# A change to a kernel

A Trainium2 kernel in raw Bass. Each change is traced through the code before it is run; then its result is given, and at the end why.

## The inputs

From the reference program:

~~~python
D_MODEL = 1024
BATCH = 1
SEQ = 256
DEPTH = 2
N_MIXERS = 2
N_LRU_LAYERS = (DEPTH + 1) // 2
N_POOL_LAYERS = DEPTH // 2
D_FF = 11 * D_MODEL // 4
D_RNN = 5 * D_MODEL // 4
LRU_HEADS = 16
LRU_HEAD_DIM = D_RNN // LRU_HEADS
CONV_WIDTH = 4
LRU_C = 8.0
POOL_WINDOWS = (2, 4, 8, 16)
POOL_GROUPS = len(POOL_WINDOWS)
POOL_GROUP_DIM = D_MODEL // POOL_GROUPS
PLE_DIM = 256
RMS_EPS = 1e-6
DA_HEADS = 4
DA_QK_DIM = 64
DA_V_DIM = 2 * DA_QK_DIM
DA_QK_WIDTH = DA_HEADS * 2 * DA_QK_DIM
DA_WIDTH = DA_HEADS * DA_V_DIM
ROPE_THETA = 500000.0
ROT_DIM = DA_QK_DIM // 4
Q_BLOCK = 128
HG_HEADS = 4
HG_K_DIM = 128
HG_V_DIM = 128
HG_K_WIDTH = HG_HEADS * HG_K_DIM
HG_V_WIDTH = HG_HEADS * HG_V_DIM
HG_CHUNK = 64
FFN_HIDDEN = -(-8 * D_MODEL // (3 * 256)) * 256
NORM_EPS = 1e-6
IN_SIZES = (DA_QK_WIDTH, DA_QK_WIDTH, DA_WIDTH,
            HG_K_WIDTH, HG_K_WIDTH, HG_K_WIDTH, HG_V_WIDTH, HG_V_WIDTH,
            D_MODEL, D_MODEL)
IN_WIDTH = sum(IN_SIZES)
def setup_inputs(seed=0):
    out = dict(first_inputs(seed))
    for name, value in second_inputs(seed + 1).items():
        if name != "x":
            out[name + "_2"] = value
    return out
def setup_inputs(seed=0):
    import zlib
    import numpy as np
    out = dict(_drawn_inputs(seed))
    spreads = {}
    factors = {'lru_b_a': 24.319,
     'lru_b_x': 8.0,
     'da_norm_2': 4.692,
     'hg_norm_2': 7.232,
     'ffn_norm_2': 2.906,
     'final_norm_2': 8.271}
    for name, (base, spread) in spreads.items():
        noise = np.random.default_rng([zlib.crc32(name.encode()), seed]).standard_normal(out[name].shape)
        drawn = base * np.exp(spread * noise) if base else spread * noise
        out[name] = __import__('jax').numpy.asarray(drawn.astype(out[name].dtype))
    for name, factor in factors.items():
        out[name] = (out[name] * factor).astype(out[name].dtype)
    return out
~~~

## The kernel

This version passes the check below. Parts that the changes do not touch are left out, as marked.

~~~python
from contextlib import ExitStack
import numpy as np
import concourse.bass as bass
from concourse import mybir
F32 = mybir.dt.float32
F32R = mybir.dt.float32r
I32 = mybir.dt.int32
U8 = mybir.dt.uint8
ALU = mybir.AluOpType
ACT = mybir.ActivationFunctionType
AX_X = mybir.AxisListType.X
P = 128
S = 256
T = S // P
D = 1024
# ... lines 16 to 19 left out
HD = 80
GT = 5
EPS = 1e-6
BW = 2048
FC = 256
CH = F // FC
RAW = 3
RING = 3
# ... lines 28 to 57 left out
SQUARES, TURNER = 22016, 22528
# ... lines 59 to 70 left out
def build(nc, a, out):
# ... lines 72 to 74 left out
    def sem(name):
        return ctx.enter_context(nc.semaphore(name))
    with ctx:
        raw = sb("raw", [P, RAW, BW])
        hi = sb("hi", [P, RING, BW], F32R)
        lo = sb("lo", [P, RING, BW], F32R)
# ... lines 81 to 85 left out
        gain = sb("gain", [P, D])
# ... lines 87 to 95 left out
        eps = sb("eps", [P, 2])
# ... lines 97 to 102 left out
        psD = ctx.enter_context(nc.psum_tensor("psD", [P, 4, 512], F32))
# ... lines 104 to 110 left out
        xn = view(XN, T, D)
# ... lines 112 to 114 left out
        squares = view(SQUARES, 512).bitcast(mybir.dt.bfloat16).rearrange("p (c d) -> p c d", c=2)
# ... lines 116 to 118 left out
        hi_ready, lo_ready, block_used = sem("hi_ready"), sem("lo_ready"), sem("block_used")
# ... lines 120 to 126 left out
        h_ready, ssq_ready, mean_ready, rms_ready = sem("h_ready"), sem("ssq_ready"), sem("mean_ready"), sem("rms_ready")
# ... lines 128 to 152 left out
        w_turned, wT_ready, att_done, att_rows = sem("w_turned"), sem("wT_ready"), sem("att_done"), sem("att_rows")
        att_square, att_sum, att_rms, att_ready = sem("att_square"), sem("att_sum"), sem("att_rms"), sem("att_ready")
        lam_in, lam_exp = sem("lam_in"), sem("lam_exp")
        merged, rows_done = sem("merged"), sem("rows_done")
# ... lines 157 to 162 stand in the diff
            return w[e * D // 2:(e + 1) * D // 2, c * FC:(c + 2) * FC].rearrange("(k p) f -> p k f", p=P)
        def rows(w, c):
            return w[c * 2 * P:(c + 1) * 2 * P, :].rearrange("(k p) n -> p k n", p=P)
        def raw_of(n):
# ... lines 167 to 173 left out
        for i in range(2):
            plan += [("norm", a["ffn1_norm"][i]), ("ffn", a["ffn1_w_gate"][i], a["ffn1_w_up"][i], a["ffn1_w_down"][i], 0.5)]
            plan += [("norm", a["mix_norm"][i]), ("lru",)] if i == 0 else [("pool", a["mix_norm"][i])]
            plan += [("norm", a["ffn2_norm"][i]), ("ffn", a["ffn2_w_gate"][i], a["ffn2_w_up"][i], a["ffn2_w_down"][i], 0.5)]
            plan += [("ple", a["ple_norm"][i], i)]
        for l in range(2):
            plan += [("renorm", a["attn_norm_2"][0], a["final_norm"])] if l == 0 else [("norm", a["attn_norm_2"][1])]
            plan += [("mix", l)]
            plan += [("norm", a["ffn_norm_2"][l]), ("ffn", a["w_gate_2"][l], a["w_up_2"][l], a["w_down_2"][l], 1.0)]
        plan += [("rescale", a["final_norm_2"])]
        BLOCKS = {"norm": 0, "renorm": 0, "rescale": 0, "ffn": 3 * CH, "lru": 2 * R // FC + R // (2 * P), "pool": 1, "ple": KT // 2 + 1,
                  "mix": 6 * D // FC + 8}
# ... lines 186 to 191 left out
        row_gains = [s[-1] for s in plan if s[0] in ("renorm", "rescale")]
        BY_ROWS = [(0, 0), (0, 1), (1, 0), (1, 1)]
        BY_COLUMNS = [(0, 0), (1, 0), (0, 1), (1, 1)]
        def by_columns(nxt):
            return nxt[0] in ("norm", "renorm", "ple")
# ... lines 197 to 199 left out
        gain_cols = slice(0, 1), slice(1, len(gains))
# ... lines 201 to 213 left out
        def _(sp):
# ... lines 215 to 230 left out
            for stage, nxt in zip(plan, plan[1:] + [("end",)]):
                kind = stage[0]
                if kind == "ffn":
# ... lines 234 to 272 left out
            sp.dma_start(out[0, P:2 * P, 512:D], h[:, 1, 512:D]).then_inc(stored, 16)
            sp.wait_ge(stored, 16 * 3)
        @block.gpsimd
        def _(pool):
# ... lines 277 to 279 left out
            for i, v in enumerate((a["lru_conv_b"], a["lru_b_a"], a["lru_b_x"], a["lru_a_param"])):
# ... lines 281 to 285 left out
            for i, g in enumerate(gains[1:]):
# ... lines 287 to 292 left out
            for m, w in enumerate((a["lru_w_a"][0], a["lru_w_x"][0])):
                for head, row, tile, part, cnt in head_pieces():
                    col = head * HD - (tile - 1) * P
                    for g in range(2):
                        pool.dma_start(band[part:part + cnt, m, g, tile, col:col + HD],
                                       w[8 * g + head, row:row + cnt, :]).then_inc(band_loaded, 16)
            if row_gains:
                pool.dma_start(gain[:], row_gains[0].rearrange("(o d) -> o d", o=1).broadcast_to([P, D])).then_inc(gain_loaded, 16)
            rescaled = updates = 0
            for stage, nxt in zip(plan, plan[1:] + [("end",)]):
                kind = stage[0]
                if kind == "renorm":
                    pool.wait_ge(gain_loaded, 16 * (rescaled + 1))
                    for i, (t, c) in enumerate(BY_COLUMNS):
                        pool.wait_ge(h_ready, 2 * T * updates + i + 1)
                        cs = slice(512 * c, 512 * (c + 1))
                        pool.tensor_tensor(xn[:, t, cs], h[:, t, cs], gain[:, cs], ALU.mult).then_inc(hg_ready, 1)
                    rescaled += 1
                    if rescaled < len(row_gains):
                        pool.wait_ge(hg_ready, 2 * T * rescaled)
                        pool.dma_start(gain[:], row_gains[rescaled].rearrange("(o d) -> o d", o=1).broadcast_to([P, D])).then_inc(gain_loaded, 16)
                if kind == "pool":
                    pool.wait_ge(pool_loaded, 48)
                    pool.tensor_tensor(view(POOL_B, D), view(POOL_B, D), view(POOL_S, D), ALU.mult).then_inc(rows_biased, 1)
                if kind in ("ffn", "lru", "pool", "ple", "mix", "renorm", "rescale"):
                    updates += 1
                if kind == "lru":
                    pool.wait_ge(h_ready, 2 * T * (updates + 1))
                    pool.dma_start(view(POOL_M, T, 4, S), a["c_pool"]).then_inc(pool_loaded, 16)
                    pool.dma_start(view(POOL_B, D), a["pool_b"].broadcast_to([P, D])).then_inc(pool_loaded, 16)
                    pool.dma_start(view(POOL_S, D), a["pool_scale"].broadcast_to([P, D])).then_inc(pool_loaded, 16)
                if kind == "lru" or kind == "ple" and stage[2] == 0:
                    i = 0 if kind == "lru" else 1
                    pool.wait_ge(h_ready, 2 * T * (updates + 1))
                    pool.dma_start(view(PTOK, T, S), a["p"][i].rearrange("b (t p) d -> p (b t) d", p=P)).then_inc(p_loaded, 16)
                if kind == "lru" or kind == "mix" and stage[1] == 0:
                    l = 0 if kind == "lru" else 1
                    pool.wait_ge(h_ready, 2 * T * (updates + 1))
# ... lines 331 to 333 left out
        def rows_of(ps, t, c, k0=0, k1=4):
            return (ps[:, 0:P * (k1 - k0)].rearrange("p (k s) -> p k s", k=k1 - k0),
                    (slice(4 * c + k0, 4 * c + k1), slice(t * P, (t + 1) * P)))
# ... lines 337 to 340 left out
        merge_pieces = [rows_of(psA[:, 2 * t + c, :], t, c) for t, c in BY_ROWS]
        pool_pieces = [(psA[:, q, :].rearrange("p (k s) -> p k s", k=2), (slice(2 * q, 2 * q + 2), slice(0, S))) for q in range(4)]
        def ple_piece():
            return psA[:, 1, :].rearrange("p (k s) -> p k s", k=2), (slice(8, 10), slice(0, S))
# ... lines 345 to 350 stand in the diff
        def halves(v, m):
            return v.rearrange("p (n e m) -> p n e m", e=2, m=m)
        def span(v):
            return v.rearrange("p a b -> p (a b)")
        @block.scalar
        def _(act):
            st = {"split": 0, "norm": 0, "updates": 0, "piece": 0, "ffn": 0, "step": 0, "rows": 0, "turned": 0, "gate": None, "gain": 0, "rstd": 0, "renorm": 0}
            def step(ins):
                ins.then_inc(act_step, 1)
                st["step"] += 1
            def settle():
                act.wait_ge(act_step, st["step"])
            def split(n_at, n):
                if isinstance(n_at, int):
# ... lines 365 to 368 left out
                    if n >= RING:
                        act.wait_ge(block_used, n - RING + 1)
                else:
                    act.wait_ge(raw_landed[n % RAW], 32 * n_at + landed_at(n))
                    act.wait_ge(block_used, 6 * n_at + (n - RING + 1))
                if n == POOL_AT:
                    act.wait_ge(pool_scaled, 1)
                act.activation(hi[:, n % RING, :], raw_of(n), ACT.Copy).then_inc(hi_ready, 1)
            def split_first():
                cs = slice(BW // 2, BW)
                act.wait_ge(raw_landed[0], 16)
                act.activation(hi[:, 0, cs], raw[:, 0, cs], ACT.Copy).then_inc(hi_ready, 1)
# ... lines 381 to 387 left out
            def piece(src, to, turns=True, nth=None):
# ... lines 389 to 392 left out
                x_hi = prod_hi[:, to] if isinstance(to, int) else xTh[:, to[0], to[1]]
                if nth is None:
                    last = act.activation(x_hi, src, ACT.Copy)
                else:
                    act.wait_ge(gains_ready, 3 if nth == RENORM else min(nth + 1, 2))
                    for j in range(src.shape[1]):
                        last = act.activation(x_hi[:, j, :], src[:, j, :], ACT.Copy, scale=gain_col[:, nth, to[0].start + j:to[0].start + j + 1])
                last.then_inc(xTh_ready, 1)
            def norm_rows(parts, n_next, early=None):
# ... lines 402 to 412 left out
                    gate(1, 1)
                piece(*parts[2], nth=st["gain"])
                if early:
                    early()
# ... lines 417 to 428 stand in the diff
                            act.wait_ge(h_ready, 2 * T * st["updates"] + 2 * t + c + 1)
                        act.activation(squares[:, c, :], h[:, t, half_of[c]], ACT.Square, accum_out=col(SSQ + 2 * t + c)).then_inc(ssq_ready, 1)
# ... lines 431 to 439 stand in the diff
                    st["renorm"] = 0
                    act.wait_ge(hg_ready, 2 * T)
                    for t, c in BY_ROWS:
                        if (t, c) == (1, 0):
                            act.wait_ge(ssq2_ready, 2)
                        act.activation(squares[:, c, :], xn[:, t, half_of[c]], ACT.Square, accum_out=col(SSQ2 + 2 * t + c)).then_inc(ssq2_ready, 1)
                    act.wait_ge(sum2_ready, 1)
                    act.activation(stat[:, ROOT2:ROOT2 + 2], stat[:, SUM2:SUM2 + 2], ACT.Sqrt, bias=eps[:, 0:1], scale=1.0 / D).then_inc(rms2_ready, 1)
# ... lines 448 to 450 left out
            act.activation(col(SPARE), eps[:, 1:2], ACT.Copy)
            n = 0
            def constants(part):
                if part == 0:
                    act.wait_ge(cpos_exp, 1)
                    act.activation(cpos[:, 1, :], cpos[:, 0, :], ACT.Exp, scale=-1.0).then_inc(cpos_exp, 1)
                if part == 1:
                    act.wait_ge(angles_ready, 1)
                    act.activation(rope[:, 0, :, :], rope[:, 4, :, :], ACT.Sin).then_inc(rope_ready, 1)
                    act.activation(rope[:, 1, :, :], rope[:, 5, :, :], ACT.Sin).then_inc(rope_ready, 1)
                if part == 2:
                    act.wait_ge(lb_in, 1)
                    act.activation(lbt[:, 6, :, :], lbt[:, 2, :, :], ACT.Sigmoid, scale=-1.0).then_inc(lb_out, 1)
                if part == 3:
                    act.activation(lbt[:, 4, :, :], lbt[:, 3, :, :], ACT.Exp, scale=-1.0).then_inc(lb_out, 1)
                if part == 4:
                    act.wait_ge(lb_out, 2)
                    act.activation(lbt[:, 5, :, :], lbt[:, 4, :, :], ACT.Ln, bias=eps[:, 1:2]).then_inc(lb_out, 1)
            for stage, nxt in zip(plan, plan[1:] + [("end",)]):
                kind = stage[0]
                if kind in ("norm", "renorm"):
                    norm_rows(norm_pieces if n else first_pieces, n + 1, None if n else split_first)
                    if kind == "renorm":
# ... lines 474 to 480 stand in the diff
                    act.wait_ge(last_scaled, 1)
                    act.dma_start(out[0, P:2 * P, 0:512], xn[:, 1, half_of[0]]).then_inc(stored, 16)
                    st["updates"] += 1
                if kind == "pool":
                    norm_stats()
# ... lines 486 to 491 left out
                    st["updates"] += 1
                if kind == "ffn":
                    def gate_half(used):
                        act.wait_ge(block_used, used)
                        act.activation(gate_l, psA[:, 0:2, S:2 * S], ACT.Copy).then_inc(gate_l_ready, 1)
                    def up_half(used):
                        act.wait_ge(block_used, used)
                        act.activation(up_l, psA[:, 2:4, S:2 * S], ACT.Copy).then_inc(up_l_ready, 1)
                    def silu(c_at, c):
                        act.wait_ge(z_ready, c_at + 1)
                        act.activation(sil[:, c % 2, :], sil[:, c % 2, :], ACT.Silu).then_inc(silu_ready, 1)
# ... lines 503 to 505 left out
                    c0 = st["ffn"] * CH
                    split_to(n)
                    gate_half(n + 1)
                    norm_stats(late=True)
                    n += 1
                    up_half(n + 1)
# ... lines 512 to 519 stand in the diff
                    prod_high(c0, 0)
                    n += 1
                    split_to(n)
                    silu(c0 + 1, 1)
                    up_half(n + 1)
# ... lines 525 to 530 stand in the diff
                            split(j, n + b + AHEAD)
                            if b % 3 == 0:
                                gate_half(6 * j + (n + b + 1))
                            if b % 3 == 1:
                                silu(2 * j + (c0 + 2 + b // 3), b // 3)
# ... lines 536 to 540 left out
                    for b in range(4):
# ... lines 542 to 550 left out
                        if b == 2 and nxt[0] == "ple":
                            piece(*ple_piece())
                        n += 1
                    st["ffn"] += 1
                    st["rows"] += 3
                    st["updates"] += 1
                if kind == "lru":
# ... lines 558 to 560 left out
                    def recurrent_gates(g):
                        for ft in range(g * GT, (g + 1) * GT):
                            act.wait_ge(gates_done, ft + 1)
                            act.activation(r[:, ft, :], psD[:, ft % 4, 0:S], ACT.Sigmoid, bias=lru_c[:, 1, ft:ft + 1]).then_inc(gates_ready, 1)
                            act.activation(ig[:, ft, :], psD[:, ft % 4, S:2 * S], ACT.Sigmoid, bias=lru_c[:, 2, ft:ft + 1]).then_inc(gates_ready, 1)
                    def half_tanh(g):
                        act.wait_ge(cpos_ready, 2)
                        act.wait_ge(gates_ready, 2 * GT * (g + 1))
                        for ft in range(g * GT, (g + 1) * GT):
                            act.activation(th[:, ft, :], r[:, ft, :], ACT.Tanh, scale=cpos[:, 4, ft:ft + 1]).then_inc(tanh_ready, 1)
                    def recurrent_decay(g):
                        act.wait_ge(tanh_ready, GT * (g + 1))
                        for ft in range(g * GT, (g + 1) * GT):
                            act.activation(r[:, ft, :], r[:, ft, :], ACT.Exp, scale=cpos[:, 5, ft:ft + 1]).then_inc(decay_ready, 1)
                        v = th[:, g * GT:(g + 1) * GT, :]
                        act.activation(v, v, ACT.Sqrt).then_inc(mult_ready, 1)
# ... lines 577 to 580 left out
                    for i in range(2 * half):
                        split_to(n)
                        if i == 0:
                            norm_stats(late=True)
# ... lines 585 to 602 left out
                    act.wait_ge(block_used, n)
# ... lines 604 to 612 left out
                if kind == "ple":
# ... lines 614 to 624 left out
                    def gate(t, c, n=n, rows_=st["rows"], rstd=st["rstd"]):
                        act.wait_ge(rstd_ready, rstd)
                        if (t, c) == (1, 1):
                            act.wait_ge(block_used, n)
                        else:
                            act.wait_ge(rows_done, rows_ - 3 + 2 * c + t + 1)
                        act.activation(view(SIG, T, D)[:, t, half_of[c]], psD[:, 2 * t + c, :], ACT.Sigmoid, scale=col(RSTD + t)).then_inc(sig_ready, 1)
                    st["gate"] = gate
                    st["updates"] += 1
                if kind == "mix":
# ... lines 635 to 643 left out
                    def logarithm(ds):
                        settle()
                        act.activation(tmp2[:, ds], tmp2[:, ds], ACT.Ln, bias=eps[:, 1:2]).then_inc(soft_ready, 1)
# ... lines 647 to 664 left out
                    def level(i):
                        act.wait_ge(decay_in, NL * l + i + 1)
                        if i == 0:
# ... lines 668 to 670 left out
                            for c in range(HEADS):
                                act.activation(ek[:, c, 0, :], f[:, c, 0, :], ACT.Exp, bias=f[:, c, 0, P - 1:P], scale=-1.0).then_inc(decay_out, 1)
                                act.activation(ek[:, c, 1, :], b[:, c, 1, :], ACT.Exp, bias=b[:, c, 1, 0:1], scale=-1.0).then_inc(decay_out, 1)
# ... lines 674 to 678 left out
                    def exponentials(u):
# ... lines 680 to 683 left out
                        for e in range(4):
                            ps = psA[:, 2 + e // 2, (e % 2) * S:(e % 2 + 1) * S]
                            act.activation(prob[:, e, :], ps, ACT.Exp, bias=stat[:, 48 + e:49 + e], scale=0.125,
                                           accum_out=stat[:, 56 + e:57 + e]).then_inc(exp_ready, 1)
# ... lines 688 to 693 left out
                    for i, (c, first) in enumerate(PROJ):
# ... lines 695 to 703 left out
                        if i == A0 + 4 + 2 * (UNITS - 1):
                            act.wait_ge(att_rows, UNITS * (l + 1))
                            act.activation(tmp_att, view(ATT, T * 512), ACT.Square).then_inc(att_square, 1)
# ... lines 707 to 714 left out
                        if i == A0 + 5 + 2 * (UNITS - 1):
                            act.wait_ge(att_sum, l + 1)
                            act.activation(stat[:, 24:32], stat[:, 16:24], ACT.Sqrt, bias=eps[:, 0:1], scale=1.0 / P).then_inc(att_rms, 1)
# ... lines 718 to 736 left out
                        if i >= QUERY and i % 2:
# ... lines 738 to 743 left out
                            for t in range(T):
                                if t == 0:
                                    act.wait_ge(tokens_done, (NP - QUERY) // 2 * l + (i - QUERY) // 2 + 1)
                                else:
                                    act.wait_ge(block_used, n)
                                act.activation(to[:, t, :], psA[:, t, :], fn, scale=col((FACTOR if fn == ACT.Tanh else RSTD) + t)).then_inc(proj_evac, 1)
# ... lines 750 to 758 left out
                    act.activation(tmp2[:, 0:T * 512], span(psD[:, 0:2, :]), ACT.Square).then_inc(rec_square, 1)
                    act.wait_ge(rec_sum, l + 1)
                    act.activation(stat[:, 24:32], stat[:, 16:24], ACT.Sqrt, bias=eps[:, 0:1], scale=1.0 / P).then_inc(rec_rms, 1)
# ... lines 762 to 774 left out
                    st["updates"] += 1
        @block.vector
        def _(dve):
            st = {"split": 0, "norm": 0, "updates": 0, "piece": 0, "ffn": 0, "step": 0, "rows": 0, "update": None, "early": 2, "gain": 0, "rescaled": 0, "updated": 0, "renorm": 0, "between": None}
            def step(ins):
                ins.then_inc(dve_step, 1)
                st["step"] += 1
            def settle():
                dve.wait_ge(dve_step, st["step"])
            def split(n_at, n):
                dve.wait_ge(hi_ready, n_at if n_at is not None else n + 1)
                dve.tensor_tensor(lo[:, n % RING, :], raw_of(n), hi[:, n % RING, :].bitcast(F32), ALU.subtract).then_inc(lo_ready, 1)
# ... lines 787 to 792 left out
            def split_first(c):
                cs = slice(c * BW // 2, (c + 1) * BW // 2)
                dve.wait_ge((first_hi, hi_ready)[c], 1)
                dve.tensor_tensor(lo[:, 0, cs], raw[:, 0, cs], hi[:, 0, cs].bitcast(F32), ALU.subtract).then_inc((first_lo, lo_ready)[c], 1)
                st["split"] = c
            def first_high():
                cs = slice(0, BW // 2)
                dve.wait_ge(first_landed, 16)
                dve.tensor_copy(hi[:, 0, cs], raw[:, 0, cs]).then_inc(first_hi, 1)
            def piece(src, to, nth=None):
                st["piece"] += 1
                dve.wait_ge(xTh_ready, st["piece"])
                x_hi, x_lo = (prod_hi[:, to], prod_lo[:, to]) if isinstance(to, int) else (xTh[:, to[0], to[1]], xTl[:, to[0], to[1]])
                if nth is None:
                    last = dve.tensor_tensor(x_lo, src, x_hi.bitcast(F32), ALU.subtract)
                else:
                    for j in range(src.shape[1]):
                        g = gain_col[:, nth, to[0].start + j:to[0].start + j + 1]
                        last = dve.scalar_tensor_tensor(x_lo[:, j, :], src[:, j, :], g, x_hi[:, j, :].bitcast(F32), ALU.mult, ALU.subtract)
                last.then_inc(xT_ready, 1)
            def inverse_root(count, width, mean, root, v, inv, t_):
                at = lambda c: stat[:, c:c + width]
                step(dve.tensor_scalar(at(v), at(mean), 1.0 / count, EPS, ALU.mult, ALU.add))
                step(dve.reciprocal(at(inv), at(root)))
# ... lines 817 to 825 left out
            def summed(t, c, n, columns):
                if (t, c) == (0, 0):
                    st["rows"] += 3
                if (t, c) == (1, 1):
                    dve.wait_ge(block_used, n)
                elif columns:
# ... lines 832 to 842 stand in the diff
                step(dve.scalar_tensor_tensor(col(STEP + t), col(INV + t), col(MEAN + t), col(INV + t), ALU.mult, ALU.mult))
                step(dve.tensor_scalar(col(NEG + t), col(INV + t), -0.5, None, ALU.mult))
                settle()
                step(dve.scalar_tensor_tensor(col(RSTD + t), col(STEP + t), -3.0, col(NEG + t), ALU.add, ALU.mult))
                settle()
            def norm_pieces_of(parts, early=None):
                update = st["update"]
                st["norm"] += 1
                st["updated"] = 0
                update(0, 0).then_inc(h_ready, 1)
                update(1, 0).then_inc(h_ready, 1)
# ... lines 854 to 860 left out
                update(0, 1).then_inc(h_ready, 1)
# ... lines 862 to 864 left out
                update(1, 1).then_inc(h_ready, 1)
# ... lines 866 to 872 left out
            def norm_stats(factor=None, row=True):
                for t in range(T):
                    root(t)
                if st["renorm"]:
                    st["renorm"] = 0
                    two = lambda c: stat[:, c:c + 2]
                    step(dve.tensor_copy(two(RSTD1), two(RSTD)))
                    dve.wait_ge(ssq2_ready, 2 * T)
                    pairs = stat[:, SSQ2:SSQ2 + 2 * T].rearrange("p (t c) -> p t c", c=2)
                    step(dve.tensor_reduce(two(SUM2), pairs, AX_X, ALU.add))
                    settle()
                    step(dve.tensor_tensor(two(SUM2), two(SUM2), two(RSTD), ALU.mult))
                    settle()
                    step(dve.tensor_tensor(two(SUM2), two(SUM2), two(RSTD), ALU.mult))
                    settle()
                    dve.memset(stat[:, 14:15], 0.0).then_inc(sum2_ready, 1)
                    dve.wait_ge(rms2_ready, 1)
                    inverse_root(D, 2, SUM2, ROOT2, V2, INV2, STEP2)
                    step(dve.tensor_tensor(two(RSTD), two(RSTD), two(INV2), ALU.mult))
                    settle()
                if factor is not None:
                    step(dve.tensor_scalar(stat[:, FACTOR:FACTOR + 2], stat[:, RSTD:RSTD + 2], factor, None, ALU.mult))
                    settle()
                dve.memset(stat[:, 15:16], 0.0).then_inc(rstd_ready, 1)
                if row:
                    for t in range(T):
                        diagonal_of(t).then_inc(turner_ready, 1)
            def rescale_rows():
                for t, c in BY_ROWS:
                    dve.tensor_scalar(h[:, t, half_of[c]], xn[:, t, half_of[c]], col(RSTD1 + t), None, ALU.mult).then_inc(h_ready, 1)
# ... lines 903 to 949 left out
            dve.memset(eps[:, 0:1], EPS).then_inc(eps_ready, 1)
            dve.memset(eps[:, 1:2], 1.0).then_inc(eps_ready, 1)
            step(dve.memset(one_row[:], 1.0))
            def constants(part):
# ... lines 954 to 1024 left out
            def loaded(t, c):
                dve.wait_ge(x_loaded[2 * c + t], 16)
                return dve.memset(col(SPARE + 1 + 2 * t + c), 0.0)
            st["update"] = loaded
            n = 0
            for stage, nxt in zip(plan, plan[1:] + [("end",)]):
                kind = stage[0]
                if kind in ("norm", "renorm"):
                    norm_pieces_of(norm_pieces if n else first_pieces, None if n else split_first)
                    if kind == "renorm":
                        st["renorm"] = 1
                        st["rescaled"] += 1
                        st["updates"] += 1
                if kind == "rescale":
                    update = st["update"]
                    st["norm"] += 1
                    dve.wait_ge(gain_loaded, 32)
                    halves_ = [(t, c) for t in range(T) for c in range(2)]
                    for t, c in halves_[:st["early"]]:
                        update(t, c).then_inc(h_ready, 1)
                    root(0)
# ... lines 1046 to 1058 stand in the diff
                    st["updates"] += 1
                if kind == "pool":
                    windows = view(POOL_M, T, 4, S)
                    def windows_of(t):
                        if t == 0:
                            dve.wait_ge(pool_loaded, 48)
                        v = windows[:, t, :, t * P:S]
                        return dve.tensor_scalar(v, v, col(RSTD + t), None, ALU.mult)
                    def biased(t, c):
                        dve.wait_ge(h_ready, 2 * T * st["updates"] + 2 * t + c + 1)
                        dve.wait_ge(rows_biased, 1)
                        dve.tensor_tensor(xn[:, t, half_of[c]], h[:, t, half_of[c]], view(POOL_B, D)[:, half_of[c]], ALU.add).then_inc(row_biased, 1)
                    st["norm"] += 1
                    for t, c in BY_ROWS[:3]:
                        st["update"](t, c).then_inc(h_ready, 1)
                    root(0)
                    windows_of(0).then_inc(turner_ready, 1)
                    st["update"](1, 1).then_inc(h_ready, 1)
                    biased(0, 0)
                    root(1)
# ... lines 1079 to 1091 left out
                    st["update"], st["early"], st["between"] = pooled, 3, n
                    st["updates"] += 1
                if kind == "ffn":
# ... lines 1095 to 1111 left out
                    c0 = st["ffn"] * CH
                    split_to(n)
                    gate_sum(c0, 0)
                    norm_stats(factor=stage[4])
                    n += 1
                    up_sum(c0, 0)
                    if st["ffn"] == 0:
                        constants(0)
# ... lines 1120 to 1122 left out
                    if st["ffn"] == 0:
# ... lines 1124 to 1136 left out
                    if st["ffn"] in (0, 1, 4):
                        constants({0: 1, 1: 2, 4: 3}[st["ffn"]])
                    if st["ffn"] in (3, 4):
                        mix_lambda_in(st["ffn"] - 3)
# ... lines 1141 to 1152 left out
                    for b in range(4):
                        if b < 2:
                            split_to(n)
                        if b == 0:
                            gate_sum(c0 + CH - 1, CH - 1)
                            scaled_gate(c0 + CH - 1, CH - 1)
                            if nxt[0] == "pool":
# ... lines 1160 to 1163 left out
                        if b == 2 and nxt[0] == "ple":
                            piece(*ple_piece())
                        if b == 2:
                            split_to(n)
                        n += 1
# ... lines 1169 to 1174 stand in the diff
                if kind == "lru":
                    half = R // FC
                    xb, xc = view(L_XB, RT, S + 3), view(L_XC, RT, S)
                    r, ig, th = view(L_R, RT, S), view(L_IG, RT, S), view(L_XB, RT, S)
# ... lines 1179 to 1181 left out
                    def evacuate(i):
                        dve.wait_ge(block_used, n + 1)
# ... lines 1184 to 1204 left out
                    def recur(g):
                        gs = slice(g * GT, (g + 1) * GT)
# ... lines 1207 to 1213 left out
                        if g == 1:
                            split_to(n + 1)
                            dve.wait_ge(block_used, n + 2)
# ... lines 1217 to 1221 left out
                    def outputs(c0, c1):
                        for c in range(c0, c1):
                            fts = slice(2 * c, 2 * c + 2)
                            dve.tensor_tensor(xc[:, fts, :], ig[:, fts, :], gelu[:, fts, :], ALU.mult).then_inc(y_ready, 1)
                    for i in range(2 * half):
                        split_to(n)
                        if i == 0:
                            norm_stats()
# ... lines 1230 to 1278 left out
                if kind == "mix":
# ... lines 1280 to 1286 left out
                    def take_forget(i):
                        dve.wait_ge(block_used, n)
# ... lines 1289 to 1295 left out
                    def take_query(i):
                        dve.wait_ge(block_used, n)
# ... lines 1298 to 1484 left out
                    dve.wait_ge(block_used, n - 2)
# ... lines 1486 to 1510 left out
        def _(pe):
            st = {"norm": 0, "piece": 0, "ffn": 0, "updates": 0, "row": 0, "turns": None, "turn_late": False}
            def features(n_at, n, to, fresh=False):
                w_hi = hi[:, n % RING, :].rearrange("p (k f) -> p k f", f=FC)
                w_lo = lo[:, n % RING, :].rearrange("p (k f) -> p k f", f=FC)
# ... lines 1516 to 1557 left out
                last.then_inc(block_used, 1)
            def feature_pairs(n_at, n, bank, fresh=False, between=None):
                w_hi = hi[:, n % RING, :].rearrange("p (k f) -> p k f", f=FC)
                w_lo = lo[:, n % RING, :].rearrange("p (k f) -> p k f", f=FC)
# ... lines 1562 to 1631 left out
                last.then_inc(block_used, 1)
            def tokens_first(n_at, n, bank_free):
                w_hi = hi[:, n % RING, :].rearrange("p (k f) -> p k f", f=512)
                w_lo = lo[:, n % RING, :].rearrange("p (k f) -> p k f", f=512)
# ... lines 1636 to 1645 left out
                last.then_inc(block_used, 1)
            def tokens_last(n_at, n, between=None):
                w_hi = hi[:, n % RING, :].rearrange("p (k f) -> p k f", f=512)
                w_lo = lo[:, n % RING, :].rearrange("p (k f) -> p k f", f=512)
                pe.wait_ge(hi_ready, n_at)
                for t in range(T):
                    for k in range(KT // 2):
                        for x in (xTh, xTl):
                            pe.matmul(psA[:, t, :], x[:, KT // 2 + k, t * P:(t + 1) * P], w_hi[:, k, :], start=False, stop=False)
                    if t == 0:
                        pe.wait_ge(lo_ready, n_at)
                    for k in range(KT // 2):
                        last = pe.matmul(psA[:, t, :], xTh[:, KT // 2 + k, t * P:(t + 1) * P], w_lo[:, k, :], start=False, stop=(k == KT // 2 - 1))
                    last.then_inc((tokens_done, block_used)[t], 1)
                    if t == 0 and between:
                        between()
            def share(n, x_hi, x_lo, to, t, cs, first, final, terms=(0, 1, 2)):
                w_hi = hi[:, n % RING, :].rearrange("p (k f) -> p k f", f=D)
                w_lo = lo[:, n % RING, :].rearrange("p (k f) -> p k f", f=D)
                ts = slice(t * P, (t + 1) * P)
                for k in range(2):
                    for e in terms:
                        x, w = ((x_hi, w_hi), (x_lo, w_hi), (x_hi, w_lo))[e]
                        for c in cs:
# ... lines 1670 to 1672 left out
            def contract(n_at, n, x_hi, x_lo, to, first=False, final=False):
                pe.wait_ge(hi_ready, n_at)
                for t in range(T):
                    share(n, x_hi, x_lo, to, t, (0, 1), first, False, (0, 1))
                pe.wait_ge(lo_ready, n_at)
                for t in range(T):
                    last = share(n, x_hi, x_lo, to, t, (0, 1), False, final, (2,))
                last.then_inc(block_used, 1)
            def contract_last(n, x, y, to, first=False, y_ready_at=None, nxt=None, late=False, between=None):
                if nxt and by_columns(nxt):
                    st["turns"] = turns_of(nxt, 2 * T * (st["updates"] + 1))
                    if late:
# ... lines 1685 to 1697 left out
                    if late:
                        share(n, *x, to, 1, (1,), first, False).then_inc(block_used, 1)
# ... lines 1700 to 1702 left out
                    share(n + 1, *y, to, 1, (1,), False, True).then_inc(block_used, 1)
                    if late:
# ... lines 1705 to 1712 left out
                if y_ready_at is not None:
                    pe.wait_ge(prod_lo_ready, y_ready_at)
                share(n + 1, *y, to, 0, (0, 1), False, True).then_inc(rows_done, 2)
                share(n + 1, *y, to, 1, (0,), False, True).then_inc(rows_done, 1)
# ... lines 1717 to 1723 stand in the diff
                st["piece"] += k
                pe.wait_ge(xT_ready, st["piece"])
            def xTh_pieces(k):
                pe.wait_ge(xTh_ready, st["piece"] + k)
            def turn(to, rows_, k, t):
                return pe.transpose(to, rows_[:, t, k * P:(k + 1) * P], ident[:])
            def turns_of(nxt, ready):
                parts = ple_pieces if nxt[0] == "ple" else first_pieces if ready is None else norm_pieces
                def turns(i):
                    if ready is None:
                        pe.wait_ge(x_loaded[i], 16)
                    else:
                        pe.wait_ge(h_ready, ready + i + 1)
# ... lines 1737 to 1761 left out
            for stage, nxt in zip(plan, plan[1:] + [("end",)]):
# ... lines 1763 to 1770 left out
                if kind == "pool":
                    windows = view(POOL_M, T, 4, S)
                    st["norm"] += 1
                    for t in range(T):
                        pe.wait_ge(h_ready, 2 * T * st["updates"] + 2 * (t + 1))
# ... lines 1776 to 1783 left out
                    w_hi, w_lo = (v[:, n % RING, :].rearrange("p (k f) -> p k f", f=FC) for v in (hi, lo))
                    st["turns"] = turns_of(nxt, 2 * T * (st["updates"] + 1))
                    for t, c in BY_COLUMNS:
# ... lines 1787 to 1797 left out
                        last.then_inc(block_used if (t, c) == (1, 1) else rows_done, 1)
# ... lines 1799 to 1802 left out
                if kind == "ffn":
# ... lines 1804 to 1836 left out
                    if nxt[0] == "ple":
                        pe.wait_ge(gate_summed, c0 + CH)
                        pe.wait_ge(p_loaded, 16 * (nxt[2] + 1))
# ... lines 1840 to 1884 left out
                if kind == "ple":
# ... lines 1886 to 1889 left out
                    share(n, *xT_rows(KT), psA, 1, (0, 1), True, True).then_inc(block_used, 1)
# ... lines 1891 to 1899 left out
                if kind == "mix":
# ... lines 1901 to 1928 left out
                    def scores(u):
# ... lines 1930 to 1933 left out
                        for e in range(2):
                            cs = slice(64 * e, 64 * e + 64)
# ... lines 1936 to 2014 left out
                    share(n, prod_hi[:, 1], prod_lo[:, 1], psA, 1, (0, 1), False, True).then_inc(block_used, 1)
# ... lines 2016 to 2032 left out
                    share(n, *xT_rows(0), psD, 1, (0, 1), True, False).then_inc(block_used, 1)
# ... lines 2034 to 2075 left out
~~~

## The check

Each version is built for the chip and then run in the instruction-level simulator with its race detector on. The run must end, and the outputs must be finite and agree with the reference within bounds. A version can fail by a data race, a semaphore race, a deadlock, NaN or inf, wrong values, a read of memory that it has not written, or a refusal by the build. The simulator fills memory that was never written with NaN and refuses most reads of bytes that still belong to an earlier tile.

## Change 1, to the kernel above

~~~diff
--- before.py
+++ after.py
@@ -157,6 +157,7 @@
         pool_scaled, row_biased = sem("pool_scaled"), sem("row_biased")
         row_scaled, last_scaled = sem("row_scaled"), sem("last_scaled")
         stored = sem("stored")
+        half_done, half_ready, half_square, half_mean = sem("half_done"), sem("half_ready"), sem("half_square"), sem("half_mean")
         def columns(w, c, n=FC):
             return w[:, c * n:(c + 1) * n].rearrange("(k p) f -> p k f", p=P)
         def half_rows(w, c, e):
@@ -345,6 +346,7 @@
         rec_pieces = [(psD[:, c, :].rearrange("p (k s) -> p k s", k=2), (slice(4 + 2 * c, 6 + 2 * c), slice(0, S))) for c in range(2)]
         att_pieces = [(psA[:, 2 + c, :].rearrange("p (k s) -> p k s", k=2), c) for c in range(2)]
         SSQ, MEAN_A, ROOT, MEAN, INV, STEP, NEG, RSTD, SPARE = 0, 4, 6, 96, 98, 100, 102, 104, 106
+        SSQ_HALF, MEAN_HALF = 110, 111
         SSQ2, SUM2, ROOT2, V2, INV2, STEP2, RSTD1, FACTOR = 112, 116, 118, 120, 122, 124, 126, 128
         half_of = (slice(0, 512), slice(512, D))
         col = lambda c: stat[:, c:c + 1]
@@ -417,12 +419,12 @@
                 for part in parts[3:]:
                     piece(*part, nth=st["gain"])
                 st["gain"] += 1
-            def norm_stats(late=False):
+            def norm_stats(late=False, last=False):
                 k = st["norm"]
                 st["norm"] = k + 1
                 act.activation(col(SPARE), eps[:, 1:2], ACT.Sqrt)
                 for t in range(T):
-                    for c in range(2):
+                    for c in range(1 if last and t == 1 else 2):
                         if late:
                             act.wait_ge(h_ready, 2 * T * (st["updates"] - st["renorm"] + 1))
                         else:
@@ -431,9 +433,18 @@
                         if c == 0:
                             act.wait_ge(ssq_ready, 2 * T * k + 2 * t + 1)
                             act.activation(col(MEAN_A + t), col(SSQ + 2 * t), ACT.Identity, bias=eps[:, 0:1], scale=1.0 / D).then_inc(mean_ready, 1)
+                    if last and t == 1:
+                        act.wait_ge(half_ready, 1)
+                        act.activation(squares[:, 1, 0:256], h[:, 1, 512:768], ACT.Square, accum_out=col(SSQ_HALF)).then_inc(half_square, 1)
+                        act.wait_ge(half_square, 1)
+                        act.wait_ge(mean_ready, T * k + t + 1)
+                        act.activation(col(MEAN_HALF), col(SSQ_HALF), ACT.Identity, bias=col(MEAN_A + t), scale=1.0 / D).then_inc(half_mean, 1)
+                        act.wait_ge(h_ready, 2 * T * st["updates"] + 2 * T)
+                        act.activation(squares[:, 1, 256:512], h[:, 1, 768:1024], ACT.Square, accum_out=col(SSQ + 3)).then_inc(ssq_ready, 1)
+                        act.wait_ge(half_mean, 1)
                     act.wait_ge(ssq_ready, 2 * T * k + 2 * t + 2)
                     act.wait_ge(mean_ready, T * k + t + 1)
-                    act.activation(col(ROOT + t), col(SSQ + 2 * t + 1), ACT.Sqrt, bias=col(MEAN_A + t), scale=1.0 / D).then_inc(rms_ready, 1)
+                    act.activation(col(ROOT + t), col(SSQ + 2 * t + 1), ACT.Sqrt, bias=col(MEAN_HALF if last and t == 1 else MEAN_A + t), scale=1.0 / D).then_inc(rms_ready, 1)
                 if late:
                     st["rstd"] += 1
                 if late and st["renorm"]:
@@ -474,7 +485,7 @@
                         st["renorm"] = 1
                         st["updates"] += 1
                 if kind == "rescale":
-                    norm_stats()
+                    norm_stats(last=True)
                     act.wait_ge(hg_ready, 2 * T + 1)
                     act.wait_ge(rstd_ready, st["rstd"] + 1)
                     act.activation(xn[:, 1, half_of[0]], xn[:, 1, half_of[0]], ACT.Copy, scale=col(RSTD + 1)).then_inc(last_scaled, 1)
@@ -512,8 +523,8 @@
                     split_to(n)
                     n += 1
                     split_to(n)
-                    if st["ffn"] in (0, 2):
-                        constants(st["ffn"] // 2)
+                    if st["ffn"] == 2:
+                        constants(1)
                     act.activation(col(SPARE), eps[:, 1:2], ACT.Silu)
                     gate_half(n + 1)
                     silu(c0, 0)
@@ -525,6 +536,9 @@
                     prod_high(c0 + 1, 1)
                     n += 1
                     split_to(n)
+                    if st["ffn"] == 0:
+                        constants(0)
+                        act.activation(col(SPARE), eps[:, 1:2], ACT.Silu)
                     n += 1
                     with act.Fori(0, (CH - 3) // 2) as j:
                         for b in range(6):
@@ -832,11 +846,14 @@
                     dve.wait_ge(rows_done, st["rows"] - 2 + 2 * c + t)
                 else:
                     dve.wait_ge(rows_done, st["rows"] - 1 + t)
-            def root(t):
+            def root(t, halves=False):
                 k = st["norm"] - 1
                 dve.wait_ge(ssq_ready, 2 * T * k + 2 * (t + 1))
-                dve.wait_ge(mean_ready, T * k + t + 1)
-                step(dve.tensor_scalar(col(MEAN + t), col(SSQ + 2 * t + 1), 1.0 / D, col(MEAN_A + t), ALU.mult, ALU.add))
+                if halves:
+                    dve.wait_ge(half_mean, 1)
+                else:
+                    dve.wait_ge(mean_ready, T * k + t + 1)
+                step(dve.tensor_scalar(col(MEAN + t), col(SSQ + 2 * t + 1), 1.0 / D, col(MEAN_HALF if halves else MEAN_A + t), ALU.mult, ALU.add))
                 dve.wait_ge(rms_ready, T * k + t + 1)
                 step(dve.reciprocal(col(INV + t), col(ROOT + t)))
                 settle()
@@ -1046,13 +1063,14 @@
                     step(dve.tensor_tensor(xn[:, 1, half_of[0]], h[:, 1, half_of[0]], gain[:, half_of[0]], ALU.mult))
                     settle()
                     dve.memset(stat[:, 14:15], 0.0).then_inc(hg_ready, 1)
-                    update(1, 1).then_inc(h_ready, 1)
+                    st["last_fed"](0).then_inc(half_ready, 1)
+                    st["last_fed"](1).then_inc(h_ready, 1)
                     def rescaled(t, c):
                         return dve.scalar_tensor_tensor(h[:, t, half_of[c]], h[:, t, half_of[c]], col(RSTD + t), gain[:, half_of[c]], ALU.mult, ALU.mult)
                     dve.wait_ge(ssq_ready, 2 * T * st["norm"] - 2)
                     rescaled(0, 0).then_inc(row_scaled, 1)
                     rescaled(0, 1).then_inc(row_scaled, 1)
-                    root(1)
+                    root(1, halves=True)
                     dve.memset(stat[:, 15:16], 0.0).then_inc(rstd_ready, 1)
                     dve.wait_ge(ssq_ready, 2 * T * st["norm"])
                     rescaled(1, 1).then_inc(row_scaled, 1)
@@ -1169,6 +1187,14 @@
                     def fed_forward(t, c, n=n, columns=by_columns(nxt)):
                         summed(t, c, n, columns)
                         return dve.scalar_tensor_tensor(h[:, t, half_of[c]], psD[:, 2 * t + c, :], col(FACTOR + t), h[:, t, half_of[c]], ALU.mult, ALU.add)
+                    def last_fed(e, n=n):
+                        if e:
+                            dve.wait_ge(block_used, n)
+                        else:
+                            dve.wait_ge(half_done, 1)
+                        cs = slice(512 + 256 * e, 512 + 256 * (e + 1))
+                        return dve.scalar_tensor_tensor(h[:, 1, cs], psD[:, 3, 256 * e:256 * (e + 1)], col(FACTOR + 1), h[:, 1, cs], ALU.mult, ALU.add)
+                    st["last_fed"] = last_fed
                     st["update"], st["early"] = fed_forward, 3
                     st["ffn"] += 1
                     st["updates"] += 1
@@ -1717,7 +1743,20 @@
                 share(n, *x, to, 1, (1,), first, False).then_inc(block_used, 1)
                 if between:
                     between()
+                if nxt and nxt[0] == "rescale":
+                    for e in range(2):
+                        last_half(n + 1, *y, to, e).then_inc((half_done, block_used)[e], 1)
+                    return
                 share(n + 1, *y, to, 1, (1,), False, True).then_inc(block_used, 1)
+            def last_half(n, x_hi, x_lo, to, e):
+                w_hi = hi[:, n % RING, :].rearrange("p (k f) -> p k f", f=D)
+                w_lo = lo[:, n % RING, :].rearrange("p (k f) -> p k f", f=D)
+                cs = slice(512 + 256 * e, 512 + 256 * (e + 1))
+                for k in range(2):
+                    for i, (x, w) in enumerate(((x_hi, w_hi), (x_lo, w_hi), (x_hi, w_lo))):
+                        last = pe.matmul(to[:, 3, 256 * e:256 * (e + 1)], x[:, k, P:2 * P], w[:, k, cs],
+                                         start=False, stop=(e == 1 and k == 1 and i == 2))
+                return last
             def xT_rows(k):
                 return xTh[:, k:k + 2], xTl[:, k:k + 2]
             def xT_pieces(k):
~~~

### Trace

1. The diff in order.
   - Four semaphores: `half_done`, `half_ready`, `half_square`, `half_mean`.
   - Stat columns `SSQ_HALF, MEAN_HALF = 110, 111`.
   - ScalarE `norm_stats(last=True)`: row tile 1's second half squared as 512:768 and 768:1024, with a mean chain.
   - ScalarE `constants(0)` moves later in the first ffn, with a Silu activation behind it.
   - VectorE `root(t, halves)` uses `half_mean` and `MEAN_HALF`.
   - VectorE rescale stage: `update(1, 1)` becomes `last_fed(0)` and `last_fed(1)`.
   - `last_fed` is defined beside `fed_forward`, on `psD[:, 3, ...]`.
   - TensorE `contract_last` with `nxt[0] == "rescale"`: its last share becomes two `last_half` calls.

2. Stat columns. Are 110 and 111 in use already? SSQ2 starts at 112, and RSTD is 104 and 105. The start-up `loaded(t, c)` clears `SPARE + 1 + 2 * t + c`, that is 107 to 110, so 110 is touched once by VectorE. That memset carries `h_ready`, and ScalarE's final statistics wait for far higher counts of `h_ready`. Column 111 is written by the Identity activation before its readers wait on `half_mean`. No conflict in the printed lines.

3. ScalarE counts, k the norm index. For t=0, `ssq_ready` rises by 2. For t=1, the loop runs c=0 only and gives 4k+3; the 768:1024 square gives 4k+4. The old total per norm, 4, is kept. `h_ready` waits: +1, +2, +3, then `2 * T * st["updates"] + 2 * T`, +4. VectorE gives three through `halves_[:3]` and one through `last_fed(1)`. `half_ready` rises once. These counts agree.

4. The arithmetic. MEAN_A+1 holds sum(0:512)/D + eps. MEAN_HALF is sum(512:768)/D plus that. ROOT+1 is the root of sum(768:1024)/D + MEAN_HALF, and VectorE's MEAN+1 uses the same terms. All 1024 columns enter once and eps once. `half_square` guards the read of SSQ_HALF, `half_mean` that of MEAN_HALF. Values are sound.

5. Buffers `squares` and `h`. Is `squares[:, 1, 0:256]` written over an unfinished write? The t=0, c=1 square is covered by the wait for `ssq_ready` at 4k+2. The next writes use 0:256 and 256:512, disjoint. ScalarE reads h 512:768 while VectorE may write 768:1024: different bytes. SBUF closes.

6. The moved `constants(0)`. It waits `cpos_exp` at 1 and raises it to 2. VectorE's part 0 stands in lines left out, so where VectorE waits for 2 cannot be placed against `prod_high(c0 + 1, 1)`. No verdict rests there. The trailing Silu to `col(SPARE)` writes a column only ScalarE is seen to use, from `eps`, long written. A table-set change costs time, not values.

7. TensorE. For "rescale", `by_columns` is false, so the row path is taken. Block n: `share(n, *x, to, 1, (1,), first, False)` writes all of `psD[:, 3, :]` and raises `block_used`. Then e=0 runs six matmuls into `psD[:, 3, 0:256]` with `start=False`, and the last raises `half_done`. Then e=1 runs six into `psD[:, 3, 256:512]`, the last with stop, raising `block_used`. Two increments of `block_used` remain, as before. The columns 0:256 already have their bits set by block n, so the adds land; per weight block the three hi/lo terms appear once each. Operands are 128 by 128 and 128 by 256 in the f32r buffers: legal.
   The caller's `nxt` argument stands in lines left out.

8. VectorE's read. `last_fed(0)` does `dve.wait_ge(half_done, 1)` and then reads `psD[:, 3, 0:256]`. `last_fed(1)` waits `block_used` at n. Is the first read ordered against e=1's writes? `half_done` comes from e=0, k=1, i=2. The next TensorE instruction is e=1, k=0, i=0, with no wait between: the loop over e contains only `last_half(...)` and its `then_inc`. So TensorE may write columns 256:512 while VectorE reads columns 0:256.

9. Do those share a bank? `psD` is [P, 4, 512] F32: index 3 is 512 x 4 = 2048 bytes, exactly one bank. Both halves, bytes 0:1024 and 1024:2048, lie in it, and both accesses span all 128 partitions, hence all four quadrants. The Trainium skill's page "PSUM — Partial Sum Buffer" states that a TensorE write against a VectorE access of the same bank and quadrant raises `PSUM_COLLISION` even at disjoint columns, that the hardware does not arbitrate, and that the guard must be by bank. A bytewise disjointness does not help here.

10. Does something else delay VectorE past the last matmul? Before `last_fed(0)` it runs `root(0)` and the product of h and gain for row tile 1. Those wait on `ssq_ready`, `mean_ready`, `rms_ready` and `gain_loaded`, which follow from `rows_done`-released rows, none from e=1. `rows_done` is raised before block n's share for bank 3, so VectorE has room to arrive early. Whichever arrives first, no semaphore separates the pair. The old code had `summed(1, 1)` wait `block_used` at n, the last write to bank 3; that wait now stands only in front of the second half.

11. Does the second read close? `last_fed(1)` waits `block_used` at n, which comes after all twelve matmuls, and it follows `last_fed(0)` on VectorE. It touches 256:512 with no TensorE write left. The read of `col(FACTOR + 1)` is of a value settled at the ffn's start. This part holds.

12. Weighing. The statistics, counts and accumulation agree with each other; the moved constants and the caller's argument cannot be settled from the lines given. The open fault is the VectorE read of bank 3 beside TensorE's still-running e=1 matmuls, unordered on every schedule, though overlap in time depends on arrival. The remaining doubt is whether the check judges PSUM by bank or only by bytes. The forecast is a data race in the form of a PSUM bank conflict on `psD[:, 3]`.

Verdict before the run: it fails with a data race (chance of passing: 33 in 100).

### Result

The version failed with a data race.

~~~text
PsumBankConflict: PSUM bank conflict (core 0): DVE READ(psD) and the earlier PE WRITE(psD) both use PSUM bank 7, partitions 0-31, and nothing orders them: the earlier instruction is PE instruction #9200 and engine DVE is only synchronized with PE instructions through #9194.
Prior Instruction I-12307 :  PE Matmult out=[dt.float32@psD_set+1792:[[2048, 128], [1, 256]]] in=[dt.float32r@lo_set+5888:[[6144, 128], [1, 256]], dt.float32r@prod_hi_set+384:[[1024, 128], [1, 128]]] start_tensor_calc=False stop_tensor_calc=True tile_size=(128, 128) tile_position=(0, 0)  update:S[block_used]++1
Current Instruction I-5385 : DVE TensorScalarPtr wait:S[half_done]>=1 out=[dt.float32@h_set+1536:[[2048, 128], [1, 256]]] in=[dt.float32@psD_set+1536:[[2048, 128], [1, 256]], dt.float32@stat_set+129:[[132, 128], [1, 1]], dt.float32@h_set+1536:[[2048, 128], [1, 256]]] op0=AluOpType.mult reverse0=False op1=AluOpType.add reverse1=False apply_transpose=False is_tensor_scalar_addr=False is_scalar_tensor_tensor=True is_tensor_tensor_scan=False negate_second_output=False  update:S[half_ready]++1
~~~

## Trying a fix

Steps 8 to 10 found it: PE #9200 is the last `e=1` matmul into `psD+1792`, DVE's `half_done` orders it only through #9194, and the read at `psD+1536` shares bank 7. The late half needs another bank; `psA` should be idle then, which keeps the overlap.

~~~diff
--- before.py
+++ after.py
@@ -158,5 +158,5 @@
         row_scaled, last_scaled = sem("row_scaled"), sem("last_scaled")
         stored = sem("stored")
-        half_done, half_ready, half_square, half_mean = sem("half_done"), sem("half_ready"), sem("half_square"), sem("half_mean")
+        half_ready, half_square, half_mean = sem("half_ready"), sem("half_square"), sem("half_mean")
         def columns(w, c, n=FC):
             return w[:, c * n:(c + 1) * n].rearrange("(k p) f -> p k f", p=P)
@@ -1190,9 +1190,11 @@
                     def last_fed(e, n=n):
                         if e:
+                            dve.wait_ge(half_ready, 1)
                             dve.wait_ge(block_used, n)
                         else:
-                            dve.wait_ge(half_done, 1)
-                        cs = slice(512 + 256 * e, 512 + 256 * (e + 1))
-                        return dve.scalar_tensor_tensor(h[:, 1, cs], psD[:, 3, 256 * e:256 * (e + 1)], col(FACTOR + 1), h[:, 1, cs], ALU.mult, ALU.add)
+                            dve.wait_ge(block_used, n - 1)
+                        cs = slice(512 + 256 * e, D)
+                        src = psA[:, 0, 0:256] if e else psD[:, 3, :]
+                        return dve.scalar_tensor_tensor(h[:, 1, cs], src, col(FACTOR + 1), h[:, 1, cs], ALU.mult, ALU.add)
                     st["last_fed"] = last_fed
                     st["update"], st["early"] = fed_forward, 3
@@ -1741,10 +1743,12 @@
                 share(n + 1, *y, to, 0, (0, 1), False, True).then_inc(rows_done, 2)
                 share(n + 1, *y, to, 1, (0,), False, True).then_inc(rows_done, 1)
-                share(n, *x, to, 1, (1,), first, False).then_inc(block_used, 1)
+                ending = bool(nxt) and nxt[0] == "rescale"
+                if ending:
+                    last_half(n + 1, *y, to, 0)
+                share(n, *x, to, 1, (1,), first, ending).then_inc(block_used, 1)
                 if between:
                     between()
-                if nxt and nxt[0] == "rescale":
-                    for e in range(2):
-                        last_half(n + 1, *y, to, e).then_inc((half_done, block_used)[e], 1)
+                if ending:
+                    last_half(n + 1, *y, psA, 1).then_inc(block_used, 1)
                     return
                 share(n + 1, *y, to, 1, (1,), False, True).then_inc(block_used, 1)
@@ -1755,6 +1759,6 @@
                 for k in range(2):
                     for i, (x, w) in enumerate(((x_hi, w_hi), (x_lo, w_hi), (x_hi, w_lo))):
-                        last = pe.matmul(to[:, 3, 256 * e:256 * (e + 1)], x[:, k, P:2 * P], w[:, k, cs],
-                                         start=False, stop=(e == 1 and k == 1 and i == 2))
+                        last = pe.matmul(to[:, 3 * (1 - e), 0:256], x[:, k, P:2 * P], w[:, k, cs],
+                                         start=(e == 1 and k == 0 and i == 0), stop=(e == 1 and k == 1 and i == 2))
                 return last
             def xT_rows(k):
~~~

All writes to `psD[:, 3]` now precede the `block_used` count of n - 1, and the last six matmuls open a group in `psA` bank 0. VectorE adds that part after `block_used` n, with `half_ready` ordering its two updates of `h`. `block_used` still rises twice. The risk is `psA`: its earlier reads likely precede `prod_lo`, but those lines are left out. The moved constants also remain unproved. Chance of passing: 80 in 100.

The patched version passed the check.

The run confirms that this order passes, with `psA` index 0 accepted for the late sum; the patched version was not run on a chip. Its forecast guessed at left-out lines for the earlier `psA` reads. This cures the fault: the first update can still run beside the last six matmuls, which now write another bank than the one it reads. It gives up `half_done` and the single update of `h` columns 768:1024, which now takes two. No hunk was tested alone.

## Why change 1 failed

The rule, from the check's message and the Trainium skill's page "PSUM — Partial Sum Buffer", is that accesses of two engines to one bank and quadrant must be ordered, whatever columns they touch.

Before the change, `update(1, 1)` reached `dve.wait_ge(block_used, n)` through `summed`, so the read followed every write to the bank.

A chip would be harmed where the two overlap in time: the page reports `PSUM_COLLISION`, status 1004 and wrong data for readers.

The trace in hindsight. The forecast was right. Step 9 decided it, with step 8's finding that nothing separates e=1 from the read. Step 10 has one false clause: "`gain_loaded`, which follow from `rows_done`-released rows". `gain_loaded` is raised by the GpSimd gain DMAs, the second issued in the renorm stage after `hg_ready`; the finding stands without it. Steps 10 and 12 speak of bank 3, which is the index inside `psD`; the message names bank 7. Step 12's doubt, whether the check judges by bank or by bytes, is settled: by bank. Steps 6 and 7 left `constants(0)` and the caller's `nxt` open, on lines left out. The named write, 256 columns wide, shows that the "rescale" branch of `contract_last` was built. The patched version keeps the moved `constants(0)` and the half-wise statistics, and passes with both.

To carry over. When a PSUM read is advanced by splitting one bank's accumulation into column halves, check that each TensorE write to that bank and quadrant, not only to the columns read, is ordered before the read or after it.
